# A change to a kernel

A Trainium2 kernel in raw Bass. Each change is traced through the code before it is run; then its result is given, and at the end why.

## The inputs

From the reference program:

~~~python
D_MODEL = 1024
BATCH = 1
SEQ = 256
DEPTH = 2
HEAD_DIM = 64
HEADS_PER_GROUP = 8
DILATION_GROUPS = ((128, 1), (512, 4), (2048, 16))
N_GROUPS = len(DILATION_GROUPS)
N_ATTN_HEADS = N_GROUPS * HEADS_PER_GROUP
QKV_WIDTH = N_ATTN_HEADS * HEAD_DIM
ATTN_OUT = HEADS_PER_GROUP * HEAD_DIM
CONV_WIDTH = D_MODEL
CONV_K = 3
D_FF = ((8 * D_MODEL // 3) + 127) // 128 * 128
IN_WIDTH = 3 * QKV_WIDTH + 3 * CONV_WIDTH + 2 * D_MODEL
NUM_BUCKETS = 32
MAX_DISTANCE = 2048
BLOCK = 128
N_SUB = 3
EPS = 1e-6
NEG_INF = -1e30
MLSTM_INNER = 2 * D_MODEL
MLSTM_HEADS = 4
MLSTM_HEAD_DIM = MLSTM_INNER // MLSTM_HEADS
MLSTM_CONV = 4
QKV_BLOCK = 4
MLSTM_CHUNK = 128
S5_GROUP = 16
S5_GROUPS = D_MODEL // S5_GROUP
S5_STATE = 64
S5_CHUNK = 128
DT_MIN = 0.001
DT_MAX = 0.1
D_FF_2 = 2816
N_EXPERTS = 8
TOP_K = 2
N_EVEN = (DEPTH + 1) // 2
N_ODD = DEPTH // 2
DEEPNORM_ALPHA = (2 * DEPTH) ** 0.25
DEEPNORM_BETA = (8 * DEPTH) ** -0.25
LN_EPS = 1e-5
_drawn_inputs = setup_inputs
def setup_inputs(seed=0):
    out = dict(first_inputs(seed))
    for name, value in second_inputs(seed + 1).items():
        if name != "x":
            out[name + "_2"] = value
    return out
def setup_inputs(seed=0):
    import zlib
    import numpy as np
    out = dict(_drawn_inputs(seed))
    spreads = {}
    factors = {'ada_b_2': 3.736,
     'ln_mix_g_2': 3.49,
     'ln_mix_b_2': 3.45,
     'ln_ffn_g_2': 3.708,
     'ln_ffn_b_2': 3.578,
     'mlstm_conv_b_2': 8.0,
     'mlstm_norm_w_2': 8.0,
     'mlstm_skip_2': 8.0,
     's5_lambda_re_2': 64.0,
     's5_lambda_im_2': 64.0,
     's5_b_re_2': 64.0,
     's5_b_im_2': 62.944,
     's5_c_re_2': 41.848,
     's5_c_im_2': 59.536,
     's5_log_dt_2': 60.096,
     's5_b_glu_2': 8.0}
    for name, (base, spread) in spreads.items():
        noise = np.random.default_rng([zlib.crc32(name.encode()), seed]).standard_normal(out[name].shape)
        drawn = base * np.exp(spread * noise) if base else spread * noise
        out[name] = __import__('jax').numpy.asarray(drawn.astype(out[name].dtype))
    for name, factor in factors.items():
        out[name] = (out[name] * factor).astype(out[name].dtype)
    return out
~~~

## The kernel

This version passes the check below. Parts that the changes do not touch are left out, as marked.

~~~python
from contextlib import ExitStack
import numpy as np
import concourse.bass as bass
from concourse import mybir
F32 = mybir.dt.float32
U32 = mybir.dt.uint32
I32 = mybir.dt.int32
ALU = mybir.AluOpType
ACT = mybir.ActivationFunctionType
AX = mybir.AxisListType.X
P = 128
D = 1024
S = 256
DEPTH = 2
DT = D // P
# ... lines 16 to 18 left out
HG = 8
NG = 3
# ... lines 21 to 25 left out
MT = 16
# ... lines 27 to 32 left out
YB = (5, 6, 4, 7)
# ... lines 34 to 44 left out
SLOTS = 3
WIDE = 2 * FT * P
BANKS = 8
LIN = 4
NARROW = 96
class Linear:
    def __init__(self, chunks, groups, width, source, adas=0, **also):
        self.chunks, self.groups, self.width, self.source = chunks, groups, width, source
        self.adas, self.also = adas, also
        self.full, self.free = [0] * LIN, [0] * LIN
        self.at = []
        for j in range(chunks):
            row = []
            for m in range(groups):
                b = (j * groups + m) % LIN
                row.append((b, self.full[b], self.free[b]))
                self.free[b] += 1
                if m < groups - 1:
                    self.full[b] += 1
            self.at.append(row)
            if j == SLOTS - 1:
                self.per_full, self.per_free = list(self.full), list(self.free)
        self.order = [(kind, n) for n in range(max(chunks, adas))
                      for kind, many in (("ada", adas), ("main", chunks)) if n < many]
        both = bool(chunks and adas)
        self.rounds = (min(chunks, adas) if both else max(chunks, adas)) // SLOTS
        self.step = 2 if both else 1
    def counts(self):
        c = {"chunk": self.chunks + self.adas, "of " + self.source: self.chunks, **self.also}
        for b in range(LIN):
            c[f"full{b}"] = self.full[b]
            c[f"free{b}"] = self.free[b]
        if self.adas:
            c["of ada"] = self.adas
        return c
class Rounds:
    def __init__(self, rounds, chunks, depth, source):
# ... lines 82 to 84 left out
        self.at, n = [], 0
        for groups in chunks:
# ... lines 87 to 94 left out
            self.at.append(row)
        self.groups = n
    def counts(self):
        c = {"chunk": self.rounds * SLOTS, "of " + self.source: self.rounds}
        for b in range(LIN):
            c[f"full{b}"] = self.rounds * self.per_full[b]
# ... lines 101 to 112 left out
def uses(**banks):
    c = {}
    for name, n in banks.items():
        c[f"full{name[1:]}"] = n
        c[f"free{name[1:]}"] = n
    return c
def with_(counts, **more):
    return {**counts, **more}
# ... lines 121 to 128 stand in the diff
        "load_x": with_(uses(b0=1, b1=1, b2=1, b3=1), cond_in=16, cond_set=1),
        "bias_rows": uses(b4=1),
        "ada0": Linear(0, 4, 32 * P, "none", adas=6),
    }
    layer = {
        "norm0": norm, "up0": up("up", 6), "down0": down("down"),
        "norm1": norm,
        "qk": Linear(6, 4, 32 * P, "w_qk", 6), "v": Linear(3, 4, 32 * P, "w_v"),
        "logits0": logits,
        "ccch": Linear(4, 4, 32 * P, "w_ccch"),
        "mix0": mix, "logits1": logits,
        "cb": Linear(2, 4, 32 * P, "w_cb"), "gate_a": Linear(2, 4, 32 * P, "w_gates"),
        "mix1": mix, "logits2": logits,
        "gate_b": Linear(2, 4, 32 * P, "w_gates"), "conv_out": Linear(2, 4, 32 * P, "w_conv_out"),
        "mix2": mix, "combine": with_(uses(b6=1, b7=1), shift=1, weights=1, mixed=1),
        "attn_out": Linear(1, 8, 32 * P, "w_attn_out", merged=1),
        "wo": Linear(2, 4, 32 * P, "w_o"), "cond": {"cond_in": 16, "cond_set": 1},
        "norm2": norm, "up2": up("up", 6), "down2": down("down"),
    }
    second = {
        "final_norm": with_(norm, h=0),
        "mod3": {"h": DT},
        "xm": Linear(4, 4, 32 * P, "m_xm", 3), "z": Linear(4, 4, 32 * P, "m_z", 3),
        "mconv": {"conv": MT, "xc": 1},
        "q": Linear(1, 16, 16 * P, "m_q"), "k": Linear(1, 16, 16 * P, "m_k"),
        "vT": Linear(1, 16, 16 * P, "m_v"), "vtok": Linear(1, 8, 16 * P, "m_v_again"),
        "gates": with_(uses(b4=1, b5=1), gate_logs=1, rows=1),
        "rows_t": with_(uses(b4=1, b5=1, b6=1), floor=1, decays=1),
# ... lines 157 to 170 stand in the diff
    expert = {
        "gather": with_(uses(b4=2, b5=3, b6=2, b7=2), picked=1),
# ... lines 173 to 179 stand in the diff
        self.stage, self.base, self.period = {}, {}, {}
        total = {}
        for part, times in stages():
            start, run = dict(total), dict(total)
            for name, what in part.items():
                self.stage[name] = what
                self.base[name] = dict(run)
                for k, n in (what.counts() if not isinstance(what, dict) else what).items():
# ... lines 188 to 195 left out
class Place:
    def __init__(self, plan, name, rep=0):
        self.name, self.what, self.rep = name, plan.stage[name], rep
        self.base, self.period = plan.base[name], plan.period[name]
    def of(self, signal, k=0, i=0, per=0):
        n = self.base.get(signal, 0) + k
        for reg, step in ((self.rep, self.period.get(signal, 0)), (i, per)):
            if isinstance(reg, int):
                n = n + reg * step
            elif step:
                n = reg * step + n
        return n
    def slot(self, pos, i=0, step=1):
        n = self.base.get("chunk", 0) + pos
        use = n // SLOTS
        for reg, per in ((self.rep, self.period["chunk"] // SLOTS), (i, step)):
            if isinstance(reg, int):
                use = use + reg * per
            elif per:
                use = reg * per + use
        return n % SLOTS, use
def walk(p, loop, main=None, ada=None):
    lin, do = p.what, {"main": main, "ada": ada}
# ... lines 219 to 234 left out
def at(i, step, k):
    return i * step + k if not isinstance(i, int) else i * step + k
# ... lines 237 to 240 left out
    def one(self):
        self.n += 1
        return 1
    def count(self, but=0):
        n = self.n - but
        for reg, step in self.rounds:
            n = reg * step + n
        return n
# ... lines 249 to 270 left out
def build(nc, dram, out, periods):
    plan = Plan()
    with ExitStack() as ctx:
        sb = lambda name, shape, dt=F32: ctx.enter_context(nc.sbuf_tensor(name, shape, dt))
        sem = lambda name: ctx.enter_context(nc.semaphore(name))
        psum = ctx.enter_context(nc.psum_tensor("psum", [P, BANKS * 512], F32))
        bank = lambda b: psum[:, b * 512:(b + 1) * 512]
        half = lambda b, k=0: psum[:, b * 512 + k * S:b * 512 + (k + 1) * S]
        ring = sb("ring", [P, SLOTS, WIDE])
        x = sb("x_t", [P, DT, S])
# ... lines 281 to 284 left out
        ones = sb("ones", [P, P])
# ... lines 286 to 290 left out
        mod1 = sb("mod1", [P, 6 * DT])
        gain = sb("gain", [P, DT])
        rms = sb("rms", [P, S])
# ... lines 294 to 302 left out
        count = sb("count", [1, NE], I32)
# ... lines 304 to 364 left out
        signal = {k: sem(k.replace(" ", "_")) for k in sorted(plan.total)
                  if k != "chunk" and not k.startswith("of ")}
        bank_free = [signal[f"free{b}"] for b in range(BANKS)]
        bank_full = [signal[f"full{b}"] for b in range(BANKS)]
        chunk_in = [sem(f"chunk_in{s}") for s in range(SLOTS)]
        chunk_done = [sem(f"chunk_done{s}") for s in range(SLOTS)]
        small_in = sem("small_in")
        ones_set = sem("ones_set")
        rows_out = sem("rows_out")
        table_out = sem("table_out")
        s5_in = sem("s5_in")
        route_in = sem("route_in")
        mgate_in = sem("mgate_in")
# ... lines 378 to 384 stand in the diff
        block = ctx.enter_context(nc.Block())
        def place(name, rep=0):
            return Place(plan, name, rep)
        def reads(p, b, k=0, i=0, per=0):
            return p.of(f"free{b}", k + 1, i, per)
        def products(p, b, k=0, i=0, per=0):
            return p.of(f"full{b}", k + 1, i, per)
        def last_ada(p):
            return p.slot(p.what.order.index(("ada", p.what.adas - 1)))
        def group_end(p, j, m, i, where):
            if m == p.what.groups - 1:
                return chunk_done[where[0]], where[1] + 2
            b, k, _ = p.what.at[j][m]
            return bank_full[b], products(p, b, k, i, 0 if isinstance(i, int) else p.what.per_full[b])
        def round_end(p, c, m, i, after=0):
            n, b, k, _ = p.what.at[c][m]
            if m == len(p.what.at[c]) - 1:
                slot, use = p.slot(c, i)
                return chunk_done[slot], use + after + 2
            return bank_full[b], products(p, b, k + after * p.what.per_full[b], i, p.what.per_full[b])
        @block.sync
        def _(sp):
            for dst, src in ((x_tok, dram["x"]), (ident[:, :], dram["ident"]), (vec[:, :], dram["vec"]),
# ... lines 408 to 411 left out
                sp.dma_start(dst, src).then_inc(small_in, 16)
            def stream(p):
                def load(source, width):
                    def chunk(n, i, where):
                        slot, use = where
                        src = dram[source][p.of("of " + source, n, i, SLOTS)]
                        sp.wait_ge(chunk_done[slot], use + 1)
                        sp.dma_start(ring[:, slot, 0:width], src).then_inc(chunk_in[slot], 16)
                    return chunk
                walk(p, loop_on(sp), load(p.what.source, p.what.width), load("ada", 32 * P))
            def stream_rounds(p):
                lin = p.what
                with sp.Fori(0, lin.rounds) as i:
                    src = dram[lin.source][p.of("of " + lin.source, 0, i, 1)]
                    for c, (lo, hi) in enumerate(zip(lin.edges, lin.edges[1:])):
                        slot, use = p.slot(c, i)
                        sp.wait_ge(chunk_done[slot], use + 1)
                        sp.dma_start(ring[:, slot, 0:hi - lo], src[:, lo:hi]).then_inc(chunk_in[slot], 16)
            def stream_sides(p):
                down = p.what
                for side in range(2):
                    src = dram[down.source][p.of("of " + down.source, side)]
                    for part, (lo, hi) in enumerate(zip(down.edges, down.edges[1:])):
                        slot, use = p.slot(side * down.parts + part)
                        sp.wait_ge(chunk_done[slot], use + 1)
                        sp.dma_start(ring[:, slot, 0:(hi - lo) * 512], src[:, lo * 512:hi * 512]).then_inc(chunk_in[slot], 16)
            for part, times in stages():
# ... lines 439 to 445 left out
                elif times > 1:
# ... lines 447 to 457 left out
        def _(pe):
# ... lines 459 to 463 left out
            def close(ins, p, j, m, slot):
                b = p.what.at[j][m][0]
                if m == p.what.groups - 1:
                    ins.then_inc(chunk_done[slot], 1)
                else:
                    ins.then_inc(signal[f"full{b}"], 1)
            def linear(p, moving, ready=None):
                lin = p.what
                depth = lin.width // P // lin.groups
                def chunk(j, i, where):
                    slot = chunk_landed(where)
                    for m in range(lin.groups):
                        b, _, k_free = lin.at[j][m]
                        pe.wait_ge(bank_free[b], reads(p, b, k_free, i, 0 if isinstance(i, int) else lin.per_free[b]))
                        for k in range(depth):
                            if ready and j == 0 and m == 0:
                                pe.wait_ge(signal["h"], ready.of("h", k + 1))
                            w = ring[:, slot, (m * depth + k) * P:(m * depth + k + 1) * P]
                            mm = pe.matmul(half(b), w, moving(k, j * lin.groups + m),
# ... lines 483 to 505 stand in the diff
                for k in range(DT):
                    pe.wait_ge(signal["squares"], p.of("squares", k + 1))
                    mm = pe.matmul(half(6), ones[:, :], h[:, k, :], start=(k == 0), stop=(k == DT - 1))
# ... lines 509 to 514 left out
            def v_product(p):
                for j in range(3):
                    slot = chunk_landed(p.slot(j))
                    for m in range(4):
                        b, _, k_free = p.what.at[j][m]
                        t, n = m // 2, m % 2
                        pe.wait_ge(bank_free[b], reads(p, b, k_free))
                        for k in range(DT):
                            mm = pe.matmul(half(b), h[:, k, t * P:(t + 1) * P],
# ... lines 524 to 526 left out
            def logits(p, g):
                for n in range(HG):
# ... lines 529 to 533 left out
                    pe.matmul(o[:, P:P + S], q[:, P:S], k, start=True, stop=True)\
                        .then_inc(signal[f"full{b}"], 1)
            def mix(p, g, lp):
                for n in range(HG):
# ... lines 538 to 543 left out
                    mm.then_inc(signal[f"full{b}"], 1)
# ... lines 545 to 559 left out
            def combine(p):
                pe.wait_ge(signal["mixed"], p.of("mixed", 1))
                for f in range(4):
# ... lines 563 to 568 left out
                    if f % 2:
                        mm.then_inc(signal[f"full{b}"], 1)
            pe.wait_ge(small_in, 128)
            p = place("load_x")
            for f in range(DT):
# ... lines 574 to 579 left out
                if f % 2:
                    mm.then_inc(signal[f"full{b}"], 1)
# ... lines 582 to 635 left out
            for t in range(TT):
                for k in range(3 * MT):
                    src = (mq, mk, mvt)[k // MT][:, k % MT, t * P:(t + 1) * P]
# ... lines 639 to 648 left out
            mm.then_inc(signal["full5"], 1)
# ... lines 650 to 658 left out
            for b in (5, 6):
# ... lines 660 to 663 left out
                mm.then_inc(signal[f"full{b}"], 1)
            p = place("scores")
            for n in range(MH):
# ... lines 667 to 671 left out
                mm.then_inc(signal[f"full{n}"], 1)
# ... lines 673 to 684 left out
            for n in range(MH):
                for t in range(TT):
# ... lines 687 to 691 left out
                    mm.then_inc(signal[f"full{b}"], 1)
            pe.wait_ge(signal["hn"], p.of("hn", 1))
            p = place("h_t")
            for f in range(MT):
# ... lines 696 to 701 left out
                if f % 2:
                    mm.then_inc(signal[f"full{b}"], 1)
# ... lines 704 to 781 left out
            pe.wait_ge(signal["h"], place("ln2").of("h", DT))
# ... lines 783 to 790 left out
            for t in range(TT):
                for f in range(DT):
# ... lines 793 to 796 left out
                    if f % 4 == 3:
                        mm.then_inc(signal[f"full{b}"], 1)
            p = place("router")
            pe.wait_ge(signal["gate"], p.of("gate", 1))
# ... lines 801 to 807 left out
            mm.then_inc(signal["full5"], 1)
# ... lines 809 to 888 left out
            pe.wait_ge(signal["h"], place("ln3").of("h", DT))
            for t in range(TT):
                for f in range(DT):
# ... lines 892 to 895 left out
                    if f % 4 == 3:
                        mm.then_inc(signal[f"full{b}"], 1)
        @block.scalar
        def _(act):
            steps = Steps(act, periods["act"])
            def evacuate(p, mine, do):
                lin = p.what
                def chunk(j, i, where):
                    for m in mine:
                        b, _, k = lin.at[j][m]
                        act.wait_ge(*group_end(p, j, m, i, where))
                        do(j, m, i, half(b)).then_inc(bank_free[b], 1)
                walk(p, loop_on(act), chunk)
            def gated(p, func, buf, bias_col=None):
                lin = p.what
                def chunk(j, i, where):
                    for m in (0, 2):
# ... lines 913 to 915 left out
                        act.activation(buf[:, m // 2, :], half(b), func).then_inc(bank_free[b], 1)
                walk(p, loop_on(act), chunk)
            def root(p, b):
                act.wait_ge(bank_free[b], reads(p, b, 0) + 1)
                act.activation(rms[:, :], rms[:, :], ACT.Sqrt).then_inc(signal["root"], 1)
            def norm(p):
                for k in range(DT):
                    act.wait_ge(bank_free[k % LIN], reads(p, k % LIN, k // LIN - 1))
                    act.activation(h[:, k, :], x[:, k, :], ACT.Square).then_inc(signal["squares"], 1)
                root(p, 5)
            def layer_norm(p):
                for k in range(DT):
                    act.wait_ge(signal["mean"], p.of("mean", k + 1))
                    act.activation(h[:, k, :], x[:, k, :], ACT.Square).then_inc(signal["squares"], 1)
# ... lines 930 to 952 left out
            for b in range(LIN):
                act.wait_ge(bank_free[b], reads(place("norm0", 0), b))
# ... lines 955 to 1007 left out
            act.activation(row(2), row(2), ACT.Exp, scale=-1.0).then_inc(act_done, steps.one())
# ... lines 1009 to 1012 left out
            act.activation(small[:, 32:40], small[:, 24:32], ACT.Exp, scale=-1.0).then_inc(signal["floor"], 1)
            act.wait_ge(bank_free[6], reads(p, 6, 0) + 1)
            act.activation(decay[:, :, :], decay[:, :, :], ACT.Exp, scale=-1.0).then_inc(signal["decays"], 1)
# ... lines 1016 to 1026 left out
            act.activation(turns_s, turns_s, ACT.Sin, scale=SIN_SCALE).then_inc(act_done, steps.one())
            act.activation(turns_c, turns_c, ACT.Sin, scale=SIN_SCALE).then_inc(signal["s5_trig"], 1)
# ... lines 1029 to 1032 left out
            act.activation(sin_s5, turn, ACT.Sin, scale=SIN_SCALE).then_inc(act_done, steps.one())
            act.wait_ge(act_done, steps.count())
            act.activation(cos_s5, cos_s5, ACT.Sin, bias=quarter, scale=-SIN_SCALE).then_inc(act_done, steps.one())
# ... lines 1036 to 1038 left out
            def inputs_in(g):
# ... lines 1040 to 1046 left out
                if g % 4 == 3:
                    act.sem_inc(chunk_in[slot], 16)
# ... lines 1049 to 1054 left out
            for half_of in range(2):
                f = slice(4 * half_of, 4 * half_of + 4)
                act.wait_ge(signal["h"], place("ln1").of("h", 4 * half_of + 4))
# ... lines 1058 to 1074 left out
            act.sem_inc(signal["k_set"], 1)
            for q in range(4):
                act.wait_ge(bank_full[YB[q]], products(p, YB[q]))
                for part in range(4):
                    for i in range(SB):
                        src = bank(YB[q])[32 * i:32 * i + 32, :].rearrange("p (f q b) -> p f q b", f=2, q=4)[:, :, part, :]
# ... lines 1081 to 1084 left out
                act.sem_inc(signal["gelu"], 1)
# ... lines 1086 to 1102 left out
            for e in steps.loop("expert", NE):
                p = place("gather", e)
                for f in range(0, DT, 2):
                    b = LIN + f % LIN
                    act.wait_ge(bank_full[b], products(p, b, f // LIN))
                    act.activation(h[:, f, :], half(b), ACT.Copy).then_inc(bank_free[b], 1)
                p = place("upE", e)
                lin = p.what
                with act.Fori(0, lin.rounds // 2) as i:
                    for c, members in enumerate(lin.at):
                        for m, (n, b, _, k) in enumerate(members):
                            act.wait_ge(*round_end(p, c, m, i))
                            act.activation(mid[:, at(i, lin.groups, n), :], half(b), ACT.Silu).then_inc(bank_free[b], 1)
                p = place("downE", e)
                for side in range(2):
                    slot, use = p.slot((side + 1) * p.what.parts - 1)
# ... lines 1119 to 1121 left out
            layer_norm(place("ln3"))
            p = place("store")
# ... lines 1124 to 1128 left out
        def _(dve):
# ... lines 1130 to 1145 left out
            def ada_next(p, col, bias_cols):
                n = 4 * p.what.adas
# ... lines 1148 to 1152 left out
            def evacuate(p, mine, do, sums=None):
                lin = p.what
                def chunk(j, i, where):
                    for m in mine:
                        dve.wait_ge(*group_end(p, j, m, i, where))
                        do(j, m, i, half(lin.at[j][m][0])).then_inc(bank_free[lin.at[j][m][0]], 1)
                walk(p, loop(p), chunk, sums)
            def gated(p, buf, dst, sums=None):
                lin = p.what
                def chunk(j, i, where):
                    for m in (1, 3):
                        b, _, k = lin.at[j][m]
                        dve.wait_ge(*group_end(p, j, m, i, where))
                        dve.wait_ge(bank_free[b - 1], reads(p, b - 1, lin.at[j][m - 1][2], i, 0 if isinstance(i, int) else lin.per_free[b - 1]) + 1)
# ... lines 1167 to 1177 stand in the diff
            def scale_x():
                dve.tensor_scalar(x[:, :, :], x[:, :, :], ALPHA, None, ALU.mult).then_inc(dve_done, steps.one())
                dve.wait_ge(dve_done, steps.count())
            def mean_square(p, b, eps):
                dve.wait_ge(bank_full[b], products(p, b))
                dve.tensor_scalar(rms[:, :], half(b), 1.0 / D, eps, ALU.mult, ALU.add).then_inc(bank_free[b], 1)
                dve.wait_ge(signal["root"], p.of("root", 1))
                dve.reciprocal(rms[:, :], rms[:, :]).then_inc(dve_done, steps.one())
                dve.wait_ge(dve_done, steps.count())
            def norm(p, dst, gains):
                mean_square(p, 5, EPS)
                for k in range(DT):
                    dve.scalar_tensor_tensor(dst[:, k, :], x[:, k, :], gains[:, k:k + 1], rms[:, :],
                                             ALU.mult, ALU.mult).then_inc(dve_done, steps.one())
                dve.wait_ge(dve_done, steps.count())
            def norm_mod(p):
                mean_square(p, 5, EPS)
                for k in range(DT + 1):
                    if k < DT:
                        dve.scalar_tensor_tensor(h[:, k, :], x[:, k, :], gain[:, k:k + 1], rms[:, :],
# ... lines 1198 to 1201 left out
            def modulate(shift, scale):
                for k in range(DT):
                    dve.tensor_scalar(h[:, k, :], x[:, k, :], mod1[:, scale + k:scale + k + 1],
# ... lines 1205 to 1215 left out
            def take_second(p, a, z):
# ... lines 1217 to 1219 left out
                dve.tensor_scalar(mod1[:, a:z], mod_next[:, a:z], 1.0, None, ALU.add).then_inc(dve_done, steps.one())
# ... lines 1221 to 1224 left out
            def layer_norm(p, g, b):
                dve.wait_ge(bank_full[5], products(p, 5))
                dve.tensor_scalar(rms[:, :], half(5), 1.0 / D, None, ALU.mult).then_inc(bank_free[5], 1)
                dve.wait_ge(bank_free[5], reads(p, 5, 0) + 1)
                for k in range(DT):
                    dve.tensor_tensor(x[:, k, :], x[:, k, :], rms[:, :], ALU.subtract).then_inc(signal["mean"], 1)
# ... lines 1231 to 1317 left out
            dve.tensor_tensor(bias_row[:, 0:383], psum[0:NG * HG, 4 * 512:4 * 512 + 383], off_mask,
                              ALU.add).then_inc(bank_free[4], 1)
            dve.wait_ge(rows_out, 16)
            p = place("ada0")
# ... lines 1322 to 1327 stand in the diff
                    dve.wait_ge(bank_free[b], reads(on("norm0"), b))
                dve.tensor_copy(lvec[:, 0:3 * DT], vec[:, bass.ds(l * (3 * DT) + VEC["norm_g"], 3 * DT)]).then_inc(dve_done, steps.one())
                dve.tensor_copy(lvec[:, 3 * DT:6 * DT],
                                vec[:, bass.ds(l * (3 * DT) + VEC["conv_w"], 3 * DT)]).then_inc(dve_done, steps.one())
                dve.wait_ge(dve_done, steps.count())
                gate = mod[:, 2 * DT:3 * DT]
                take_first(on("norm0"), 0, True)
# ... lines 1335 to 1341 stand in the diff
                         dve.tensor_copy(qk[:, at(i, 12, 4 * j + m), :], ps), ada_sums(on("qk")))
                ada_next(on("qk"), 0, ada_b(2, l))
                evacuate(on("v"), (1, 3), lambda j, m, i, ps:
# ... lines 1345 to 1359 left out
                for m in range(DT):
                    b = p.what.at[0][m][0]
                    dve.wait_ge(*group_end(p, 0, m, 0, p.slot(0)))
                    dve.tensor_tensor(sig_a[:, m, :], sig_a[:, m, :], half(b), ALU.mult).then_inc(bank_free[b], 1)
# ... lines 1364 to 1376 stand in the diff
            modulate(0, DT)
            rest = VEC["ada_b_2"] + 3 * DT
            evacuate(place("xm"), (1, 3), lambda j, m, i, ps:
                     dve.tensor_copy(xm[:, at(i, 12, 4 * j + m), :], ps), ada_sums(place("xm")))
# ... lines 1381 to 1421 left out
            one_row = ones[0:MH, 0:1].to_broadcast([MH, S])
# ... lines 1423 to 1499 left out
            for f in range(MT):
# ... lines 1501 to 1503 left out
                e = dve.scalar_tensor_tensor(mh[:, f, :], half(b, f % 2), vcol("mlstm_norm_w_2", f),
# ... lines 1505 to 1508 left out
                    e.then_inc(dve_done, steps.one())
            for b in range(LIN):
                dve.wait_ge(bank_free[b], reads(place("m_out"), b))
# ... lines 1512 to 1518 stand in the diff
            ada_next(place("up3"), 0, vcol("ada_b_2", 6 * DT, 6 * DT))
            scale_x()
            p = place("s5_b")
# ... lines 1522 to 1570 left out
            for src, rounded, dst in ((25, 26, 25), (4, 5, 2), (6, 10, 3)):
                dve.tensor_scalar(s(rounded), s(src), 1.0, ROUND, ALU.mult, ALU.add).then_inc(dve_done, steps.one())
# ... lines 1573 to 1575 left out
                e = dve.tensor_tensor(s(dst), s(src), s(rounded), ALU.subtract)
# ... lines 1577 to 1606 left out
            later_outputs(0)
            later_outputs(1)
            down = place("down3")
# ... lines 1610 to 1615 stand in the diff
                if f in (0, 1):
                    later_outputs(2 + f)
                elif f in (2, 3, 4):
                    earlier_inputs(f - 2)
                    if f == 4:
                        dve.sem_inc(signal["s5_consts"], 1)
                elif f == 5:
# ... lines 1623 to 1630 left out
            take_second(place("ln1"), 0, 6 * DT)
            layer_norm(place("ln1"), vcol("ln_ffn_g_2", 0, DT), vcol("ln_ffn_b_2", 0, DT))
            sp5 = place("s5")
            for half_of in range(2):
                for k in range(4 * half_of, 4 * half_of + 4):
                    dve.tensor_scalar(h[:, k, :], x[:, k, :], mod1[:, DT + k:DT + k + 1], mod[:, k:k + 1],
                                      ALU.mult, ALU.add).then_inc(signal["h"], 1)
                f = slice(4 * half_of, 4 * half_of + 4)
                dve.wait_ge(signal["h"], place("ln1").of("h", 4 * half_of + 4))
# ... lines 1640 to 1647 left out
            for q in range(4):
# ... lines 1649 to 1667 left out
                for src, dst in ((pr[0], z_r), (pr[2], z_i)):
                    dve.tensor_tensor_scan(dst, mag, src.rearrange("p n b -> p (n b)"), 0.0, ALU.mult, ALU.add)\
# ... lines 1670 to 1683 left out
            p = place("glu")
            for j in range(4):
                for m in (0, 2):
                    b, _, k = p.what.at[j][m]
                    f = 2 * j + m // 2
                    dve.wait_ge(*group_end(p, j, m, 0, p.slot(j)))
                    dve.wait_ge(bank_free[b + 1], reads(p, b + 1, p.what.at[j][m + 1][2]) + 1)
                    dve.scalar_tensor_tensor(y_t[:, f, :], half(b), vcol("s5_b_glu_2", f),
                                             val2[:, m // 2, :], ALU.add, ALU.mult).then_inc(bank_free[b], 1)
            for b in range(LIN):
# ... lines 1694 to 1702 stand in the diff
            lg = small[:, 80:96].rearrange("p (t n) -> p t n", t=TT)
            top = small[:, 96:112].rearrange("p (t n) -> p t n", t=TT)
            idx = small[:, 112:128].rearrange("p (t n) -> p t n", t=TT)
            gate = small[:, 64:80].rearrange("p (t n) -> p t n", t=TT)
# ... lines 1707 to 1725 left out
            for t in range(TT):
                dve.tensor_scalar(gate[:, t, :], iota8[:, :], idx[:, t, 0:1], small[:, 132 + t:133 + t],
# ... lines 1728 to 1731 left out
            dve.tensor_tensor(gate, gate, gate2, ALU.add).then_inc(dve_done, steps.one())
# ... lines 1733 to 1736 left out
            for t in range(TT):
                e = dve.scalar_tensor_tensor(chosen[:, t * NE:(t + 1) * NE], iota8[:, :], idx[:, t, 0:1], gate2[:, t, :],
                                             ALU.is_equal, ALU.add)
                if t == TT - 1:
                    e.then_inc(signal["gate"], 1)
# ... lines 1742 to 1745 left out
            dve.tensor_tensor_scan(ranks_t, ones[0:NE, 0:1].to_broadcast([NE, S]), chosen_t, 0.0,
                                   ALU.mult, ALU.add).then_inc(dve_done, steps.one())
            dve.wait_ge(dve_done, steps.count())
            dve.tensor_tensor(rms[0:NE, :], ranks_t, chosen_t, ALU.mult).then_inc(bank_free[5], 1)
# ... lines 1750 to 1757 left out
            dve.tensor_copy(listed[:, 0:NE, TT:2 * TT], gate.rearrange("p t e -> p e t")).then_inc(dve_done, steps.one())
# ... lines 1759 to 1776 left out
            for e in steps.loop("expert", NE):
                p = place("gather", e)
                for f in range(1, DT, 2):
                    b = LIN + f % LIN
                    dve.wait_ge(bank_full[b], products(p, b, f // LIN))
                    dve.tensor_copy(h[:, f, :], half(b)).then_inc(bank_free[b], 1)
# ... lines 1783 to 1785 left out
                lin = p.what
                for i in steps.loop("upE rounds", lin.rounds // 2):
                    for c, members in enumerate(lin.at):
                        for m, (n, b, _, k) in enumerate(members):
                            dve.wait_ge(*round_end(p, c, m, i, lin.rounds // 2))
                            o = mid[:, at(i, lin.groups, n), :]
                            dve.tensor_tensor(o, o, half(b), ALU.mult).then_inc(bank_free[b], 1)
                pick(at(e, 1, 1))
                p = place("downE", e)
                for side in range(2):
                    slot, use = p.slot((side + 1) * p.what.parts - 1)
# ... lines 1797 to 1799 left out
                for f in range(DT):
                    b = LIN + f % LIN
                    dve.wait_ge(bank_full[b], products(p, b, f // LIN))
                    dve.tensor_tensor(acc[:, f, :], acc[:, f, :], half(b), ALU.add).then_inc(bank_free[b], 1)
            for b in range(LIN, BANKS):
# ... lines 1805 to 1813 stand in the diff
                dve.wait_ge(bank_full[b], products(p, b))
                dve.tensor_copy(y_tok[:, b // 2, (b % 2) * 512:(b % 2 + 1) * 512], bank(b))\
                    .then_inc(y_set_dve, 1)
        @block.gpsimd
        def _(pool):
            steps = Steps(pool, periods["pool"])
            for b in range(BANKS):
                pool.sem_inc(signal[f"free{b}"], 1)
            for s in range(SLOTS):
                pool.sem_inc(chunk_done[s], 1)
            def load_cond(row):
                src = bass.AP(dram["cond"].tensor, row * D, [[0, P], [1, D]])
                pool.dma_start(cond[:, :], src).then_inc(signal["cond_in"], 16)
            load_cond(0)
            pool.memset(ones[:, :], 1.0).then_inc(ones_set, 1)
# ... lines 1829 to 1831 left out
            src = bass.AP(dram["bias_rows"].tensor, P - 1, [[383, NG * HG], [-1, P], [1, S]])
            pool.dma_start(dram["bias_table"], src).then_inc(table_out, 16)
            pool.wait_ge(table_out, 16)
            for l in range(DEPTH):
                for g in range(NG):
# ... lines 1837 to 1841 left out
                    else:
                        for b in range(LIN):
                            pool.wait_ge(bank_free[b], reads(place("norm1", l), b))
                    src = dram["bias_table"][g * HG:(g + 1) * HG].rearrange("h i j -> i h j")
                    pool.dma_start(bias[:, :, :], src).then_inc(signal["bias_in"], 16)
# ... lines 1847 to 1853 left out
            for b in range(LIN):
                pool.wait_ge(bank_free[b], reads(place("ln0"), b))
# ... lines 1856 to 1915 left out
        "steps": np.tile(np.arange(1, NB + 1, dtype=np.float32), (P, 1)),
# ... lines 1917 to 1946 left out
        "m_out": by_tile(a["mlstm_w_out_2"][0], 2),
# ... lines 1948 to 1962 left out
def program(nc, arrays, periods):
    dram = {}
    for name, a in arrays.items():
        dram[name] = nc.dram_tensor(f"in_{name}_dram", a.shape, mybir.dt.from_np(a.dtype),
                                    kind="ExternalInput").ap()
    dram["m_v_again"] = dram["m_v"]
    dram["bias_rows"] = nc.dram_tensor("bias_rows_dram", (NG * HG, 383), F32, kind="Internal").ap()
    dram["bias_table"] = nc.dram_tensor("bias_table_dram", (NG * HG, P, S), F32, kind="Internal").ap()
# ... lines 1971 to 1982 left out
~~~

## The check

Each version is built for the chip and then run in the instruction-level simulator with its race detector on. The run must end, and the outputs must be finite and agree with the reference within bounds. A version can fail by a data race, a semaphore race, a deadlock, NaN or inf, wrong values, a read of memory that it has not written, or a refusal by the build. The simulator fills memory that was never written with NaN and refuses most reads of bytes that still belong to an earlier tile.

## Change 1, to the kernel above

~~~diff
--- before.py
+++ after.py
@@ -121,8 +121,10 @@
 def stages():
     up = lambda src, adas=0: Linear(11, 4, 32 * P, src, adas)
     down = lambda src: Linear(4, 2, 44 * P, src)
-    norm = with_(uses(b5=1), squares=DT, root=1, h=DT)
+    norm = with_(uses(b5=1), squares=DT, most_squares=1, root=1, h=DT)
     ln = with_(uses(b5=1, b6=1), mean=DT, squares=DT, root=1, h=DT)
+    ln_after = with_(ln, most_x=1)
+    ln_along = with_(ln, x_summed=DT)
     logits = with_(uses(b4=4, b5=4), maxima=1, probs=HG, bias_in=16)
     mix = uses(b4=4, b5=4, b6=1, b7=1)
     prologue = {
@@ -157,14 +159,14 @@
         "scores": uses(b0=1, b1=1, b2=1, b3=1),
         "numer": with_(uses(b0=2, b1=2, b2=2, b3=2, b7=1), mvar=1, mroot=1, hn=1),
         "h_t": with_(uses(b0=2, b1=2, b2=2, b3=2), mh=1),
-        "m_out": Linear(4, 2, 32 * P, "m_out"), "ln0": ln,
+        "m_out": Linear(4, 2, 32 * P, "m_out"), "ln0": ln_after,
         "up3": up("up_3", 12), "down3": down("down_3"),
         "s5_b": {"s5_dt": 1, "s5_turns": 1, "s5_trig": 1, "s5_consts": 1, "s5_tables": 1, "s5_waves": 1},
-        "ln1": ln,
+        "ln1": ln_after,
         "s5_v": Made(2),
         "s5_k": with_(uses(b4=1, b7=1), k_zero=1, k_set=1),
         "s5": with_(uses(b0=2, b4=1, b5=1, b6=1, b7=1), free2=2, us_act=16, us_dve=16, states=4, gelu=4),
-        "glu": Linear(4, 4, 32 * P, "glu"), "ln2": ln,
+        "glu": Linear(4, 4, 32 * P, "glu"), "ln2": ln_along,
         "router": with_(uses(b4=2, b5=1), top=1, ratio=1, gate=1, picked=1),
         "tokens": uses(b0=1, b1=1, b2=1, b3=1),
     }
@@ -173,7 +175,7 @@
         "upE": Rounds(4, (4, 4, 3), DT, "up_e"), "downE": Sides((0, 8, 15, 22), "down_e"),
         "scatter": uses(b4=2, b5=2, b6=2, b7=2),
     }
-    epilogue = {"ln3": ln, "store": uses(b0=1, b1=1, b2=1, b3=1)}
+    epilogue = {"ln3": ln_along, "store": uses(b0=1, b1=1, b2=1, b3=1)}
     return [(prologue, 1), (layer, DEPTH), (second, 1), (expert, NE), (epilogue, 1)]
 class Plan:
     def __init__(self):
@@ -378,7 +380,6 @@
         y_set_act = sem("y_set_act")
         y_set_dve = sem("y_set_dve")
         stored = sem("stored")
-        x_summed = sem("x_summed")
         act_done = sem("act_done")
         dve_done = sem("dve_done")
         pool_done = sem("pool_done")
@@ -483,23 +484,29 @@
                                            start=(k == 0), stop=(k == depth - 1))
                         close(mm, p, j, m, slot)
                 walk(p, loop, chunk)
-            def over_features(b, src):
-                for k in range(DT):
-                    mm = pe.matmul(half(b), ones[:, :], src[:, k, :], start=(k == 0), stop=(k == DT - 1))
-                mm.then_inc(signal[f"full{b}"], 1)
             def norm(p):
                 pe.wait_ge(bank_free[5], reads(p, 5))
-                for k in range(DT):
-                    pe.wait_ge(signal["squares"], p.of("squares", k + 1))
-                    mm = pe.matmul(half(5), ones[:, :], h[:, k, :], start=(k == 0), stop=(k == DT - 1))
-                mm.then_inc(signal["full5"], 1)
+                pe.wait_ge(signal["most_squares"], p.of("most_squares", 1))
+                pe.matmul(half(5), ones[:, :], h[:, 0, :], start=True, stop=False)
+                pe.wait_ge(signal["squares"], p.of("squares", DT))
+                pe.matmul(half(5), ones[:, :], h[:, DT - 1, :], start=False, stop=True).then_inc(signal["full5"], 1)
+            def mean(p):
+                pe.wait_ge(bank_free[5], reads(p, 5))
+                if "most_x" in p.what:
+                    pe.wait_ge(signal["most_x"], p.of("most_x", 1))
+                    pe.matmul(half(5), ones[:, :], rms[:, :], start=True, stop=False)
+                    for b in range(LIN):
+                        pe.wait_ge(bank_free[b], reads(p, b))
+                    pe.matmul(half(5), ones[:, :], x[:, DT - 1, :], start=False, stop=True).then_inc(signal["full5"], 1)
+                else:
+                    for b in range(LIN):
+                        pe.wait_ge(bank_free[b], reads(p, b))
+                    for k in range(DT):
+                        pe.wait_ge(signal["x_summed"], p.of("x_summed", k + 1))
+                        mm = pe.matmul(half(5), ones[:, :], x[:, k, :], start=(k == 0), stop=(k == DT - 1))
+                    mm.then_inc(signal["full5"], 1)
             def layer_norm(p, between=None):
-                for b in range(LIN):
-                    pe.wait_ge(bank_free[b], reads(p, b))
-                if p.name in ("ln2", "ln3"):
-                    pe.wait_ge(x_summed, 1 if p.name == "ln2" else 2)
-                pe.wait_ge(bank_free[5], reads(p, 5))
-                over_features(5, x)
+                mean(p)
                 if between:
                     between()
                 pe.wait_ge(bank_free[6], reads(p, 6))
@@ -1167,11 +1174,32 @@
                         o = dst[:, at(i, 6, 2 * j + m // 2), :]
                         dve.tensor_tensor(o, buf[:, m // 2, :], half(b), ALU.mult).then_inc(bank_free[b], 1)
                 walk(p, loop(p), chunk, sums)
-            def add_to_x(p, scale):
+            def squares_so_far(p, f):
+                dve.wait_ge(signal["squares"], p.of("squares", f + 1))
+                e = dve.tensor_tensor(h[:, 0, :], h[:, 0, :], h[:, f, :], ALU.add)
+                if f == DT - 2:
+                    e.then_inc(signal["most_squares"], 1)
+                else:
+                    e.then_inc(dve_done, steps.one())
+                    dve.wait_ge(dve_done, steps.count())
+            def x_so_far(p, f):
+                e = dve.tensor_tensor(rms[:, :], x[:, 0, :] if f == 1 else rms[:, :], x[:, f, :], ALU.add)
+                if f == DT - 2:
+                    e.then_inc(signal["most_x"], 1)
+                else:
+                    e.then_inc(dve_done, steps.one())
+                    dve.wait_ge(dve_done, steps.count())
+            def add_to_x(p, scale, after):
                 lin = p.what
                 for j in range(lin.chunks):
                     for m in range(lin.groups):
                         f, b = j * lin.groups + m, lin.at[j][m][0]
+                        if f > 1 and "most_squares" in after.what:
+                            squares_so_far(after, f - 1)
+                        elif f > 1:
+                            for k in range(LIN):
+                                dve.wait_ge(bank_free[k], reads(after, k) - 2 + (4 + k < f))
+                            x_so_far(after, f - 1)
                         dve.wait_ge(*group_end(p, j, m, 0, p.slot(j)))
                         dve.scalar_tensor_tensor(x[:, f, :], half(b), scale[:, f:f + 1], x[:, f, :],
                                                  ALU.mult, ALU.add).then_inc(bank_free[b], 1)
@@ -1322,6 +1350,8 @@
             dve.wait_ge(signal["cond_set"], p.of("cond_set", 0))
             walk(p, loop(p), None, ada_sums(p))
             ada_next(p, 0, ada_b(0))
+            for f in range(1, DT - 1):
+                squares_so_far(place("norm0", 0), f)
             for l in steps.loop("layer", DEPTH):
                 on = lambda name: place(name, l)
                 for b in range(LIN):
@@ -1335,7 +1365,7 @@
                 norm_mod(on("norm0"))
                 gated(on("up0"), act2, mid, ada_sums(on("up0")))
                 ada_next(on("up0"), 0, ada_b(1, l))
-                add_to_x(on("down0"), gate)
+                add_to_x(on("down0"), gate, on("norm1"))
                 take_first(on("norm1"), 1, False)
                 norm_mod(on("norm1"))
                 evacuate(on("qk"), (1, 3), lambda j, m, i, ps:
@@ -1364,13 +1394,13 @@
                 for b in range(LIN):
                     dve.wait_ge(bank_free[b], reads(on("wo"), b))
                 dve.tensor_tensor(merged[:, :, :], merged[:, :, :], sig_a[:, :, :], ALU.add).then_inc(signal["merged"], 1)
-                add_to_x(on("wo"), gate)
+                add_to_x(on("wo"), gate, on("norm2"))
                 dve.wait_ge(signal["cond_set"], on("cond").of("cond_set", 1))
                 take_first(on("norm2"), 2, True)
                 norm_mod(on("norm2"))
                 gated(on("up2"), act2, mid, ada_sums(on("up2")))
                 ada_next(on("up2"), 0, ada_b(3, l))
-                add_to_x(on("down2"), gate)
+                add_to_x(on("down2"), gate, place("norm0", at(l, 1, 1)))
             p = place("final_norm")
             norm(p, x, vcol("final_g", 0, DT))
             take_second(place("mod3"), 0, 3 * DT)
@@ -1512,7 +1542,7 @@
             dve.tensor_tensor(mh[:, :, :], mh[:, :, :], zs[:, :, :], ALU.mult).then_inc(signal["mh"], 1)
             take_second(place("m_out"), 3 * DT, 6 * DT)
             scale_x()
-            add_to_x(place("m_out"), mod1[:, 2 * DT:3 * DT])
+            add_to_x(place("m_out"), mod1[:, 2 * DT:3 * DT], place("ln0"))
             layer_norm(place("ln0"), vcol("ln_mix_g_2", 0, DT), vcol("ln_mix_b_2", 0, DT))
             modulate(3 * DT, 4 * DT)
             gated(place("up3"), act2, mid, ada_sums(place("up3")))
@@ -1610,6 +1640,10 @@
             for f in range(DT):
                 j, m = f // 2, f % 2
                 b = down.what.at[j][m][0]
+                if f > 1:
+                    for k in range(LIN):
+                        dve.wait_ge(bank_free[k], reads(place("ln1"), k) - 2 + (4 + k < f))
+                    x_so_far(place("ln1"), f - 1)
                 dve.wait_ge(*group_end(down, j, m, 0, down.slot(j)))
                 dve.scalar_tensor_tensor(x[:, f, :], half(b), mod1[:, 5 * DT + f:5 * DT + f + 1], x[:, f, :],
                                          ALU.mult, ALU.add).then_inc(bank_free[b], 1)
@@ -1694,9 +1728,7 @@
                 dve.wait_ge(bank_free[b], reads(place("ln2"), b))
             for f in range(DT):
                 dve.scalar_tensor_tensor(x[:, f, :], y_t[:, f, :], mod1[:, 2 * DT + f:2 * DT + f + 1],
-                                         x[:, f, :], ALU.mult, ALU.add).then_inc(dve_done, steps.one())
-            dve.wait_ge(dve_done, steps.count())
-            dve.sem_inc(x_summed, 1)
+                                         x[:, f, :], ALU.mult, ALU.add).then_inc(signal["x_summed"], 1)
             layer_norm(place("ln2"), vcol("ln_mix_g_2", DT, DT), vcol("ln_mix_b_2", DT, DT))
             modulate(3 * DT, 4 * DT)
             p = place("router")
@@ -1805,9 +1837,7 @@
                 dve.wait_ge(bank_free[b], reads(place("ln3"), b))
             for f in range(DT):
                 dve.scalar_tensor_tensor(x[:, f, :], acc[:, f, :], mod1[:, 5 * DT + f:5 * DT + f + 1],
-                                         x[:, f, :], ALU.mult, ALU.add).then_inc(dve_done, steps.one())
-            dve.wait_ge(dve_done, steps.count())
-            dve.sem_inc(x_summed, 1)
+                                         x[:, f, :], ALU.mult, ALU.add).then_inc(signal["x_summed"], 1)
             layer_norm(place("ln3"), vcol("ln_ffn_g_2", DT, DT), vcol("ln_ffn_b_2", DT, DT))
             p = place("store")
             for b in (0, 2):
~~~

### Trace

1. The diff, hunk by hunk.
- `stages`: `norm` gains `most_squares=1`. `ln_after` (ln0, ln1) gains `most_x=1`, and `ln_along` (ln2, ln3) gains `x_summed=DT`.
- The standalone semaphore `x_summed` goes, and a plan signal of that name replaces it.
- PE `norm`: two matmuls into bank 5, over `h[:, 0]` and `h[:, 7]`. PE `mean`: two matmuls over `rms` and `x[:, 7]`, or eight over `x` paced by `x_summed`.
- DVE: `squares_so_far` sums into `h[:, 0]`, `x_so_far` sums into `rms`, and `add_to_x` calls one of them for f > 1.
- DVE before the layer loop: six calls of `squares_so_far` for `norm0`.
- Callers pass the following stage, and the down3 loop gets its own copy of the `x_so_far` code.
- ln2 and ln3: the x updates now increment `x_summed` one by one, and the `dve_done` wait and the `sem_inc` go.

2. Names and the plan. `signal` is made for every key of `plan.total` except "chunk" and the "of " names, so `most_squares`, `most_x` and `x_summed` exist. `most_squares` is incremented once per norm stage: by the six calls before the loop, by the three `add_to_x` calls in each layer, and with none for `final_norm` beyond the last `down2`. That is 1 + 3·2 = 7. The plan holds 3·2 in the layers plus 1 for `final_norm`, also 7. For l = 1, `place("norm0", at(l, 1, 1))` is rep 2, which is the base of `norm0` plus two periods. `norm0` is first in `layer` and `final_norm` is first in `second`, so the values coincide.

3. Is `squares_so_far` ordered with ACT? ACT `norm` writes `h[:, k]` after `bank_free[k % LIN]` reaches `reads(p, k % LIN, k // LIN - 1)`, and increments `squares`. At f = 2 DVE waits for `squares` ≥ base + 2, then adds `h[:, 1]` into `h[:, 0]`. ACT k = 0 and k = 1 need only x[0] and x[1], already issued on DVE. A middle trip, f = 4, waits for base + 4 and needs x[3]. At f = 7 it waits for base + 7, and x[6] has been issued, so no cycle forms. Each sum but the last increments `dve_done` and waits, which orders the next read of `h[:, 0]`. The last, with f − 1 = 6, increments `most_squares`.

4. Is the PE side of `norm` ordered? PE waits for `most_squares`, reads `h[:, 0]`, waits for `squares` base + 8, then reads `h[:, 7]`. `start=True` then `stop=True` form one group in bank 5. `norm_mod` rewrites `h` only after `mean_square` waits for `bank_full[5]`, and that increment rides on the second matmul. TensorE matmuls complete in program order, so both reads are behind it.

5. Do the six calls before the loop hang? They need ACT's squares of `norm0`, which depend on banks 0 to 3 freed in `load_x`. `ada0` has zero main chunks and adds no frees there. No printed line makes ACT wait for DVE's loop body first; the ACT lines just before are left out.

6. Now `add_to_x` on `m_out`, with `after = place("ln0")`. `ln_after` has no `most_squares`, so the `elif f > 1` branch runs:
`dve.wait_ge(bank_free[k], reads(after, k) - 2 + (4 + k < f))`.
Let M be the base of `free{k}` at `m_out`. Pool gives one initial increment, so the semaphore stands at M + 1 before `m_out`. `m_out` is `Linear(4, 2, ...)`: eight groups, bank f % 4, two frees for each bank. The base at `ln0`, the next stage, is M + 2, and `reads(after, k)` is M + 3. The threshold is therefore M + 1 + (4 + k < f).

7. First trip with f = 2. The four thresholds are all M + 1, the value before any free of `m_out`. They pass with neither x[0] nor x[1] complete. Then `x_so_far(after, 1)` issues `rms = x[:, 0, :] + x[:, 1, :]`. Those two were written by the `scalar_tensor_tensor` instructions of f = 0 and f = 1, whose only increments are `bank_free[0]` and `bank_free[1]`, reaching M + 2. Waiting for the write of x[1] needs bank 1 ≥ M + 2.

8. Does something else order that read? Between f = 1's update and `x_so_far` there is no other wait. The `group_end` wait for f = 2 comes after `x_so_far`. PE's wait for bank 0 ≥ M + 2 before product f = 4 is seen by DVE only at f = 4. `scale_x` waited before f = 0, so it does not cover these writes.

9. Later trips. At f = 5 bank 0's threshold is M + 2, the free of x[0], while x[4] needs M + 3. At f = 7 banks 0, 1 and 2 stand at M + 2, while x[6] needs bank 2 at M + 3. Each trip asks for one free too few, so the newest x tile is never awaited. The waits cannot block, so there is no deadlock here.

10. Does queue order on DVE suffice? The Trainium skill's Vector page says the DRAIN does not make a same-engine read-after-write safe: with no semaphore between two consecutive DVE ops, measured reads were stale. In-order issue therefore does not close this, and the read of `x[:, 1, :]` is unordered with its write.

11. The down3 loop has the same thresholds against `ln1`; `s5_b` between the two uses no banks. The trips with f > 1 run `x_so_far` first, before `group_end`, and some left-out work may wait at the end of a trip. It shares the weakness at least in its written waits.

12. `mean` for ln0: `most_x` orders `rms`, and the four waits at `reads(p, b)` order x[7]. For ln2 and ln3 PE waits for `x_summed` base + k + 1 before each read, and DVE's later subtraction waits for `bank_full[5]`. The removed `dve_done` wait is thereby covered. The summed operands are fp32 SBUF tiles of [128, 256], legal for both engines.

13. Weighing. The layers come first and their new ordering holds. At `m_out`, f = 2, DVE reads x[0] and x[1] with thresholds that are already met before they are written, on every schedule. Values may still come out right, but a race detector should flag the access first. The forecast is a data race on `x`.

Verdict before the run: it fails with a data race (chance of passing: 6 in 100).

### Result

The version failed with a data race.

~~~text
RaceCondition: Single-core race (core 0)
READ(x_t) without proper synchronization with prior op WRITE(x_t) which is DVE instruction #1054, but this READ is only synchronized with DVE instructions through #1053.
Prior Instruction I-9546 : DVE TensorScalarPtr wait:S[full0]>=131 out=[dt.float32@x_t_set:[[2048, 128], [1, 256]]] in=[dt.float32@psum_set:[[4096, 128], [1, 256]], dt.float32@mod1_set+16:[[48, 128], [1, 1]], dt.float32@x_t_set:[[2048, 128], [1, 256]]] op0=AluOpType.mult reverse0=False op1=AluOpType.add reverse1=False apply_transpose=False is_tensor_scalar_addr=False is_scalar_tensor_tensor=True is_tensor_tensor_scan=False negate_second_output=False  update:S[free0]++1
Current Instruction I-9553 : DVE TensorTensor wait:S[free3]>=131 out=[dt.float32@rms_set:[[256, 128], [1, 256]]] in=[dt.float32@x_t_set:[[2048, 128], [1, 256]], dt.float32@x_t_set+256:[[2048, 128], [1, 256]]] op=AluOpType.add  update:S[dve_done]++1
~~~

## Trying a fix

Step 7 found it: I-9546 is the f = 0 write of `x[:, 0, :]` and increments `free0`; I-9553 is `x_so_far`'s sum. Its own `free3` threshold, 131, is M + 1. Each threshold lacks the term `(k < f)`, also in the down3 loop.

~~~diff
--- before.py
+++ after.py
@@ -1199,5 +1199,5 @@
                         elif f > 1:
                             for k in range(LIN):
-                                dve.wait_ge(bank_free[k], reads(after, k) - 2 + (4 + k < f))
+                                dve.wait_ge(bank_free[k], reads(after, k) - 2 + (k < f) + (4 + k < f))
                             x_so_far(after, f - 1)
                         dve.wait_ge(*group_end(p, j, m, 0, p.slot(j)))
@@ -1643,5 +1643,5 @@
                 if f > 1:
                     for k in range(LIN):
-                        dve.wait_ge(bank_free[k], reads(place("ln1"), k) - 2 + (4 + k < f))
+                        dve.wait_ge(bank_free[k], reads(place("ln1"), k) - 2 + (k < f) + (4 + k < f))
                     x_so_far(place("ln1"), f - 1)
                 dve.wait_ge(*group_end(down, j, m, 0, down.slot(j)))
~~~

Before product f, bank k has been freed (k < f) + (4 + k < f) times in the stage, so each threshold now counts exactly the updates already issued. At f = 2 banks 0 and 1 need M + 2; at f = 7 bank 2 needs M + 3. No wait asks for a later update, so no deadlock follows. The remaining risk is `rms` as the new accumulator, since left-out lines before `m_out` or inside down3 may use it. Chance of passing: 83 in 100.

The patched version passed the check.

The run confirms that the corrected waits in `add_to_x` and the down3 loop, tried together, pass; neither hunk was tested alone, and the patched version was not run on a chip. The patch cures the fault: each sum waits for the newest x tile. It keeps the whole change. The forecast's doubt about `rms` was a guess at left-out lines and did not show.

## Why change 1 failed

The deciding rule is the Trainium skill's Vector page, as in step 10. Before the change no trip of this loop read an x tile that an earlier trip had written: PE summed x after its `bank_free` waits, and DVE's `layer_norm` waited for `bank_full[5]`.

On a chip x[1] is exposed: the very next DVE op reads it, though this fp32 shape is not measured there. The named x[0] pair has one op between, which that page says removed the staleness.

The trace in hindsight. The forecast was right. Steps 6 and 7 decided it, and both hold: the thresholds of M + 1, and the read of x[0] and x[1] at f = 2.

Step 13 says the thresholds are already met, which the wait for `reads(place("m_out"), b)` supports although the trace did not cite it. Step 5 left the ACT lines before its norm open, and the failing run reached `m_out`, beyond that point. Step 11 rested on left-out lines at the end of the down3 trips. The failing run stopped earlier, so that place was not tested there; the patched version has the corrected wait in it. The patched version also keeps the `most_squares`, `mean` and `x_summed` code of steps 3, 4 and 12, and passes.

To carry over. When a running sum is moved between producing instructions of the same engine, work out each wait's threshold for the first trips and check that the waits together cover the completion of every write that the sum reads, the newest tile's included. Vector issue order does not stand in for that wait.
